# A change to a kernel

A Trainium2 kernel in raw Bass. Each change is traced through the code before it is run; then its result is given, and at the end why.

## The inputs

From the reference program:

~~~python
D_MODEL = 1024
BATCH = 1
SEQ = 256
DEPTH = 2
NORM_EPS = 1e-6
D_FF = 256 * ((8 * D_MODEL // 3 + 255) // 256)
CHUNK = 64
MIX_W = D_MODEL
M_DH = 64
M_W = MIX_W // 4
M_HEADS = M_W // M_DH
R_DH = 64
R_W = MIX_W // 4
R_HEADS = R_W // R_DH
ROPE_BASE = 10000.0
G_DH = 128
G_W = MIX_W - M_W - R_W
G_HEADS = G_W // G_DH
CONV_K = 4
IN_SIZES = (M_W, M_W, M_W, M_W, M_HEADS, M_HEADS,
            R_W, R_W, R_W, R_W,
            G_W, G_W, G_W, G_W, G_HEADS, G_HEADS)
IN_W = sum(IN_SIZES)
D_MIX = D_MODEL
GLA_HEADS = 4
GLA_WIDTH = D_MIX // 2
GLA_DV = GLA_WIDTH // GLA_HEADS
GLA_DK = GLA_DV // 2
GLA_GATE_RANK = 16
GLA_GATE_NORMALIZER = 16.0
SGU_WIDTH = D_MIX - GLA_WIDTH
SGU_GROUPS = 4
SGU_GROUP_DIM = SGU_WIDTH // SGU_GROUPS
SGU_WINDOW = 128
COL_Q = GLA_HEADS * GLA_DK
COL_K = GLA_HEADS * GLA_DK
COL_V = GLA_WIDTH
COL_R = GLA_WIDTH
COL_A = GLA_GATE_RANK
COL_SU = SGU_WIDTH
COL_SV = SGU_WIDTH
PEER_HEADS = 8
PEER_NKEYS = 128
PEER_TOPK = 16
PEER_DQ = 256
def setup_inputs(seed=0):
    out = dict(first_inputs(seed))
    for name, value in second_inputs(seed + 1).items():
        if name != "x":
            out[name + "_2"] = value
    return out
def setup_inputs(seed=0):
    import zlib
    import numpy as np
    out = dict(_drawn_inputs(seed))
    spreads = {}
    factors = {'m_i_bias': 64.0,
     'm_out_norm': 4.452,
     'r_out_norm': 4.469,
     'g_out_norm': 3.413,
     'ffn2_norm': 3.595,
     'b_gate_2': 4.482,
     'gla_norm_g_2': 7.229,
     'sgu_ln_g_2': 7.656,
     'sgu_ln_b_2': 18.335,
     'sgu_b_2': 17.37}
    for name, (base, spread) in spreads.items():
        noise = np.random.default_rng([zlib.crc32(name.encode()), seed]).standard_normal(out[name].shape)
        drawn = base * np.exp(spread * noise) if base else spread * noise
        out[name] = __import__('jax').numpy.asarray(drawn.astype(out[name].dtype))
    for name, factor in factors.items():
        out[name] = (out[name] * factor).astype(out[name].dtype)
    return out
~~~

## The kernel

This version passes the check below. Parts that the changes do not touch are left out, as marked.

~~~python
from contextlib import ExitStack
import numpy as np
import concourse.bass as bass
from concourse import mybir
F32 = mybir.dt.float32
U32 = mybir.dt.uint32
F32R = mybir.dt.float32r
F16 = mybir.dt.float16
ALU = mybir.AluOpType
ACT = mybir.ActivationFunctionType
AX_X = mybir.AxisListType.X
P = 128
D = 1024
T = 256
NB = T // P
DC = D // P
DEPTH = 2
D_FF = 2816
FT = D_FF // P
SBUF_BASE = 16512
RING = 3
SPLIT = 3
NKEYS = 128
TOPK = 16
PH = 8
HK = PH * TOPK
# ... lines 27 to 31 left out
UNITS_BODY = 12
U_FIRST = 92
POOL_LOWS = 18
EXP_AT = (19, 39, 76)
ZEROED = 16
# ... lines 37 to 43 stand in the diff
C_RET, C_COS, C_SIN, C_N1 = 0, 1024, 1088, 1152
P_FFN1, P_MIX, P_FFN2, P_Y, P_CONV = 0, 8, 16, 24, 32
# ... lines 46 to 50 left out
Q_TOK = Q_K1 + 256
Q_N = Q_TOK + 1
# ... lines 53 to 78 left out
    for part, stages in parts:
# ... lines 80 to 86 left out
def build_program(nc, x, stream, consts, consts1, levels, p1, p2, swt, wa, wgu, rows1, rows2, rows3, out):
    ctx = ExitStack()
    with ctx:
        def sem(name):
            return ctx.enter_context(nc.semaphore(name))
# ... lines 92 to 100 stand in the diff
        wsp = at("wsp", place, [P, SPLIT, 2, 1024], F32R)
        place += 4 * SPLIT * 2048
# ... lines 103 to 121 stand in the diff
        topi = at("topi", place + 1024, [P, 2 * PH, TOPK], U32)
        posi = at("posi", place + 3072, [P, PH, TOPK], U32)
# ... lines 124 to 127 left out
        pr2 = at("pr2", place, [P, DEPTH, Q_N])
        place += -(-4 * DEPTH * Q_N // 32) * 32
        st = at("st", place, [P, 32])
        moments = st[:, 24:28].rearrange("p (b s) -> p b s", b=NB)
        gmx = at("gmx", place + 128, [P, PH])
# ... lines 133 to 136 left out
        back = (back0, back1, back23[:, 0, :], back23[:, 1, :])
        assert SBUF_BASE + place + 1248 + 1024 <= nc.sbuf_usable_end and SBUF_BASE >= nc.sbuf_base
        W = [ctx.enter_context(nc.psum_tensor(f"work{i}", [P, 512], F32)) for i in range(4)]
        ACC = [ctx.enter_context(nc.psum_tensor(f"acc{i}", [P, 512], F32)) for i in range(4)]
        ident = cst[:, C_ID:C_ID + 128]
# ... lines 142 to 144 left out
        used = [0]
# ... lines 146 to 232 left out
        used[0] = mark
# ... lines 234 to 249 left out
        sq2 = area(512)
# ... lines 251 to 258 stand in the diff
        slot_loaded = [sem(f"slot_loaded{i}") for i in range(RING)]
        unit_done = sem("unit_done")
# ... lines 261 to 274 left out
        h_back = sem("h_back")
# ... lines 276 to 281 stand in the diff
        zeroed = sem("zeroed")
        scattered = sem("scattered")
        oh_equal = sem("oh_equal")
# ... lines 285 to 291 stand in the diff
        high_done = sem("high_done")
# ... lines 293 to 296 left out
        act_low = sem("act_low")
# ... lines 298 to 301 left out
        def ev(name):
            if name not in named:
                named[name] = sem(name)
            return named[name]
# ... lines 306 to 309 left out
        class Group:
            def __init__(self, part, name):
                self.k, self.j, self.u = BASE[part, name]
            def bank(self, q):
                return W[(self.k + q) % 4]
            def claim(self, pe, q, it=0):
                n = (self.k + q) // 4
                if n > 0:
                    pe.wait_ge(bank_free[(self.k + q) % 4], n + it)
            def ready(self, eng, q):
                eng.wait_ge(job_done, self.j + q + 1)
            def ready_unit(self, eng, i, it=0):
                eng.wait_ge(unit_done, self.u + i + 1 + it)
            def free(self, ins, q):
                ins.then_inc(bank_free[(self.k + q) % 4], 1)
            def freed(self, eng, q, it=0):
                eng.wait_ge(bank_free[(self.k + q) % 4], (self.k + q) // 4 + 1 + it)
            def unit(self, pe, i, it=0):
                n = self.u + i
                pe.wait_ge(low_done, n + 1 + it)
                return wsp[:, n % SPLIT, :, :]
        class Pairs(Group):
            def bank(self, c):
                return W[(self.k + c // 2) % 4][:, T * (c % 2):T * (c % 2) + T]
            def both(self, c):
                return W[(self.k + c // 2) % 4][:, :]
            def free(self, ins, c, n=1):
# ... lines 337 to 344 stand in the diff
            def __call__(self, ins):
# ... lines 346 to 348 left out
        class Splitter:
            def __init__(self, eng, high):
                self.eng, self.high, self.next = eng, high, 0
            def one(self, n, it=0, body=6):
                src, dst = ring[:, n % RING, :], wsp[:, n % SPLIT, :, :]
                if self.high:
                    self.eng.wait_ge(slot_loaded[n % RING], 16 * (n // RING + 1) + (16 * body // RING) * it)
                    if n >= SPLIT:
                        self.eng.wait_ge(unit_done, n - SPLIT + 1 + body * it)
                    self.eng.activation(dst[:, 0, :], src, ACT.Copy).then_inc(high_done, 1)
                else:
                    self.eng.wait_ge(high_done, n + 1 + body * it)
                    self.eng.tensor_tensor(dst[:, 1, :], src, dst[:, 0, :].bitcast(F32), ALU.subtract)\
                        .then_inc(low_done, 1)
            def upto(self, n):
                while self.next <= min(n, UNITS - 1):
                    self.one(self.next)
                    self.next += 1
# ... lines 367 to 381 left out
        def _(sp):
            sp.dma_start(h[:, 0, :], x[0:P, :]).then_inc(x_in[0], 16)
            sp.dma_start(h[:, 1, :], x[P:T, :]).then_inc(x_in[1], 16)
            sp.dma_start(cst[:, :], consts).then_inc(first_in, 16)
            sp.dma_start(pr1[:, :, :], p1.rearrange("l p n -> p l n")).then_inc(first_in, 16)
            for n in range(RING):
                sp.dma_start(ring[:, n, :], stream[n]).then_inc(slot_loaded[n], 16)
            def load(n, it=0, body=0):
                sp.wait_ge(low_done, n - RING + 1 + body * it)
                sp.dma_start(ring[:, n % RING, :], stream[bass.ds(it * body + n, 1)].rearrange("a p n -> p (a n)"))\
                  .then_inc(slot_loaded[n % RING], 16)
            def loads(a, b):
                rounds = (b - a) // RING
                if rounds > 1:
# ... lines 396 to 398 left out
                    a += RING * rounds
                for n in range(a, min(b, UNITS)):
# ... lines 401 to 415 stand in the diff
                U, U2, V = (Group(f"peer{l}", name) for name in ("U", "U2", "V"))
# ... lines 417 to 423 left out
                for q in range(full * UNITS_BODY, NKEYS - 2):
                    load(U.u + ahead + q)
                    if q < U_FIRST:
                        act_out(U, l, q, q)
# ... lines 428 to 434 stand in the diff
                for q in range(NKEYS - 2, NKEYS):
                    act_out(U2, l, q, q - U_FIRST)
                sp.wait_ge(unit_done, V.u)
                second_back(l, 2)
                second_back(l, 3)
# ... lines 440 to 446 stand in the diff
                with sp.Fori(0, full) as it:
                    for q in range(UNITS_BODY):
# ... lines 449 to 455 left out
            for b in range(NB):
                sp.wait_ge(ev("out_ready"), b + 1)
                sp.dma_start(out[P * b:P * b + P, :], h[:, b, :]).then_inc(stored, 16)
            sp.wait_ge(stored, 16 * NB)
        served = [0]
        def serve(pool, a, times=1):
            for _ in range(times):
                served[0] += 1
                pool.wait_ge(ev("square_ready"), served[0])
                pool.tensor_tensor(a, a, mhalf.broadcast_to(a.shape), ALU.pow).then_inc(ev("rsqrt_ready"), 1)
# ... lines 466 to 486 left out
        def _(pool):
            def load_rows(a, b):
                pool.dma_start(rows[:, 0:a.shape[0]], a.partition_broadcast(P)).then_inc(rows_in, 16)
                pool.dma_start(rows[:, 1024:1024 + b.shape[0]], b.partition_broadcast(P)).then_inc(rows_in, 16)
# ... lines 491 to 512 left out
            for l in range(DEPTH):
# ... lines 514 to 538 left out
                pool.dma_start(saved, h).then_inc(h_saved, 16)
                pool.wait_ge(h_saved, 16 * (l + 1))
                U = Group(f"peer{l}", "U")
                first = U.u + 3
                pool.wait_ge(low_done, first)
                with pool.Fori(0, POOL_LOWS // RING) as it:
                    for n in range(first, first + RING):
                        pool.wait_ge(high_done, n + 1 + RING * it)
# ... lines 547 to 553 stand in the diff
                        pool.wait_ge(scattered, ROUND * (PH * l + i))
                    for n in range(TOPK * i, TOPK * i + TOPK):
# ... lines 556 to 568 stand in the diff
        def _(pe):
            PARTS = ((0, 0), (0, 1), (1, 0))
# ... lines 571 to 578 stand in the diff
                    if x is not None:
# ... lines 580 to 583 left out
                mm.then_inc(unit_done, 1)
            def wide_unit(G, i, out_, it=0, x=None):
# ... lines 586 to 593 left out
                mm.then_inc(unit_done, 1)
            def norm_xT(part, src, first, second, busy, between=None):
                G = Pairs(part, "xT")
# ... lines 597 to 603 stand in the diff
                        pe.wait_ge(ev(first[0]), first[1])
                    elif c == DC // 2 and first[0] == "xs_ready":
                        pe.wait_ge(ev(first[0]), first[1] + 1)
                    pe.transpose(G.bank(c)[:, 0:128], src[:, 0, 128 * c:128 * c + 128], ident)
# ... lines 608 to 615 stand in the diff
                    elif c == DC // 2 and second[0] == "xs_ready":
# ... lines 617 to 632 left out
            def down_unit(G, i, act, first, last, it=0):
                w = G.unit(pe, i, it)
                for b in range(NB):
                    order = [(m, n) for n in range(2) for m in range(3)] if last else [(m, n) for m in range(3) for n in range(2)]
                    for m, n in order:
                        pa, pw = PARTS[m]
                        mm = pe.matmul(ACC[2 * b + n][:, :], lhsT=act[:, pa, 128 * b:128 * b + 128],
                                       rhs=w[:, pw, 512 * n:512 * n + 512],
                                       start=(first and m == 0), stop=(last and m == 2))
                        if last and m == 2 and n == 0:
                            mm.then_inc(ev("half_block"), 1)
                    if last and b == 0:
                        mm.then_inc(ev("first_block"), 1)
                mm.then_inc(unit_done, 1)
# ... lines 647 to 1087 left out
            def peer(part, l):
# ... lines 1089 to 1119 left out
                pe.wait_ge(ev("sel_ready"), 3 * (l + 1))
# ... lines 1121 to 1124 left out
                U2 = Group(part, "U2")
                for q in range(U_FIRST, NKEYS):
                    U2.claim(pe, q - U_FIRST)
                    product_unit(U2, q - U_FIRST, U2.bank(q - U_FIRST)[:, 0:T])
                    for g in range(groups_behind(q - 1), groups_behind(q)):
# ... lines 1130 to 1133 left out
                        slot = oh[:, g % OH_SLOTS]
# ... lines 1135 to 1138 left out
                        mm.then_inc(g_done, 1)
                G = Group(part, "V")
                pe.wait_ge(g_moved, GROUPS * (l + 1))
# ... lines 1142 to 1148 stand in the diff
                    for q in range(6):
# ... lines 1150 to 1155 stand in the diff
                mix1(f"mix1{l}", l)
                ffn(f"ffn2{l}", 3 * l + 3, (2 * l + 1) * FT)
# ... lines 1158 to 1161 left out
        def _(act):
            step = Chain(act, act_step)
            split = Splitter(act, True)
            def xsp_highs(part, name, gain, first=0, n=DC, dst=xsp):
                G = Group(part, name)
                for q in range(n):
                    c = first + q
                    G.ready(act, q)
                    act.activation(dst[:, 0, c, :], G.bank(q)[:, 0:T], ACT.Copy,
                                   scale=1.0 if gain is None else gain[:, c:c + 1]).then_inc(xsp_high, 1)
# ... lines 1172 to 1218 left out
                def gate(t, it=0):
                    G.freed(act, 2 * t, it)
                    if tiles + t >= 2:
                        act.wait_ge(prod_done, tiles + t - 1 + 2 * it)
                    act.activation(sil[:, t % 2, :], gsum[:, t % 2, :], ACT.Silu).then_inc(silu_done, 1)
# ... lines 1224 to 1481 left out
            def peer(part, l):
# ... lines 1483 to 1491 left out
                for q in range(4):
                    G.ready(act, q)
                    G.free(act.activation(sc1[:, 512 * q:512 * q + 512], G.bank(q)[:, :], ACT.Copy), q)
                G, U2 = Group(part, "U"), Group(part, "U2")
# ... lines 1496 to 1510 stand in the diff
                exponentials(0, selv[:, 0, 2, 0:HK // 2])
# ... lines 1512 to 1514 left out
                exponentials(2, selv[:, 1, 2, :])
                activate_all(EXP_AT[2], U_FIRST)
# ... lines 1517 to 1554 stand in the diff
            for l in range(DEPTH):
                ffn(f"ffn1{l}", l, P_FFN1, f"ffn2{l - 1}" if l else None, 2 * l * FT)
# ... lines 1557 to 1564 left out
        def _(dve):
            step = Chain(dve, dve_step)
            ts, tt, stt = dve.tensor_scalar, dve.tensor_tensor, dve.scalar_tensor_tensor
# ... lines 1568 to 1605 left out
            def rms(part, gain):
                rms_scale()
                for b in range(NB):
                    scaled()
                    for n in range(2):
                        s = slice(512 * n, 512 * n + 512)
                        ts(xs[:, b, s], h[:, b, s], st[:, 2 + b:3 + b], None, ALU.mult).then_inc(ev("xs_ready"), 1)
# ... lines 1613 to 1620 left out
                    dve.wait_ge(first_in, 32)
# ... lines 1622 to 1634 stand in the diff
                    hs = h[:, b, 512 * n:512 * n + 512]
# ... lines 1636 to 1643 left out
            def add_to_h(part, last, scale_acc, scale_h):
                add_block(0, last, scale_acc, scale_h)
                add_block(1, last, scale_acc, scale_h)
                h_added(dve, part)
            def ffn(part, l, gain, tiles):
# ... lines 1649 to 1665 left out
                def low(t, it=0):
                    dve.wait_ge(prod_done, tiles + t + 1 + 2 * it)
                    dve.wait_ge(act_high, tiles + t + 1 + 2 * it)
                    tt(hsp[:, t % 2, 1, :], prod[:, t % 2, :], hsp[:, t % 2, 0, :].bitcast(F32), ALU.subtract)\
                        .then_inc(act_low, 1)
# ... lines 1671 to 1686 left out
                gate_sum(FT - 1)
                split.upto(G.u + 3 * FT - 1)
# ... lines 1689 to 1695 stand in the diff
                    summed[0] += 1
                    dve.wait_ge(ev("head_sums"), summed[0])
                    ts(ss[:, b, :], ss[:, b, :], 1.0 / d, eps, ALU.mult, ALU.add).then_inc(ev("square_ready"), 1)
# ... lines 1699 to 1707 left out
            def mix1(part, l):
# ... lines 1709 to 1953 left out
                for b in range(NB):
                    summed[0] += 1
                    dve.wait_ge(ev("head_sums"), summed[0])
                    ts(ssq[:, b, :], ssq[:, b, :], 1.0 / 128, EPS1, ALU.mult, ALU.add).then_inc(ev("square_ready"), 1)
# ... lines 1958 to 1967 left out
                ins.then_inc(ev("y_ready"), 1)
# ... lines 1969 to 1975 stand in the diff
                for b in range(NB):
# ... lines 1977 to 1991 left out
                if part is None:
                    dve.memset(st[:, 31:32], 0.0).then_inc(side_free, 1)
# ... lines 1994 to 2018 left out
            def mix2(part, l):
# ... lines 2020 to 2108 left out
                dve.memset(st[:, 31:32], 0.0).then_inc(rows_free, 1)
# ... lines 2110 to 2125 left out
                dve.memset(st[:, 30:31], 0.0).then_inc(ev("y_ready"), 1)
# ... lines 2127 to 2133 stand in the diff
                step(dve.match_replace(tmp, vals[:, 0:8], src, LOWEST))
# ... lines 2135 to 2138 left out
            def peer(part, l):
                split.upto(Group(part, "tt").u + 1)
                x_lows(part, None)
                U = Group(part, "U")
# ... lines 2143 to 2183 left out
                def less_the_first(b, first, n):
                    g3 = by_head(b, first, n)
# ... lines 2186 to 2188 left out
                def gates_of(b, first, n):
                    exps[0] += 1
                    g3 = by_head(b, first, n)
# ... lines 2192 to 2199 stand in the diff
                    step(ts(spots[:, k], selv[:, 0, 0, k], 256.0, pr2[:, l, Q_TOK:Q_TOK + 1], ALU.mult, ALU.add))
# ... lines 2201 to 2212 left out
                dve.wait_ge(low_done, split.next)
# ... lines 2214 to 2219 left out
                dve.memset(st[:, 31:32], 0.0).then_inc(acc_free, 1)
# ... lines 2221 to 2251 left out
                for m in range(2):
# ... lines 2253 to 2258 stand in the diff
                S = Group(part, "selT")
# ... lines 2260 to 2267 left out
                def one_hot(g):
                    n = GROUPS * l + g
                    if g >= OH_SLOTS:
                        dve.wait_ge(g_done, n - OH_SLOTS + 1)
                    slot = oh[:, g % OH_SLOTS]
# ... lines 2273 to 2275 left out
                def gate_parts(g):
                    n = GROUPS * l + g
                    dve.wait_ge(oh_equal, n + 1)
                    slot = oh[:, g % OH_SLOTS]
# ... lines 2280 to 2289 left out
                U2 = Group(part, "U2")
# ... lines 2291 to 2302 stand in the diff
                gate(1)
# ... lines 2304 to 2307 left out
                for q in range(NKEYS - 4, NKEYS):
# ... lines 2309 to 2320 stand in the diff
                    low(j)
# ... lines 2322 to 2328 stand in the diff
            for l in range(DEPTH):
# ... lines 2330 to 2376 left out
    first = {n: u for n, (_, _, u) in BASE.items()}
    def put(part, name, a, i=0, step=1):
# ... lines 2379 to 2399 left out
        for name, at, n in (("ttk", 0, 4), ("ttv", 4, 4), ("ttq0", 8, 2), ("ttq1", 10, 2), ("ttm0", 12, 2), ("ttm1", 14, 2)):
# ... lines 2401 to 2404 left out
        for at, name in ((P_FFN1, "ffn1_norm"), (P_MIX, "mix_norm"), (P_FFN2, "ffn2_norm")):
# ... lines 2406 to 2411 left out
        gates = np.concatenate([s[4], s[5], s[14], s[15]], 1)
# ... lines 2413 to 2433 left out
    rows2 = np.stack([np.stack([v["ln_in_g_2"], v["ln_in_b_2"]])] +
                     [np.stack([v[f"ln{n}_g_2"][l], v[f"ln{n}_b_2"][l]]) for l in range(DEPTH) for n in (1, 2)])
# ... lines 2436 to 2452 left out
~~~

## The check

Each version is built for the chip and then run in the instruction-level simulator with its race detector on. The run must end, and the outputs must be finite and agree with the reference within bounds. A version can fail by a data race, a semaphore race, a deadlock, NaN or inf, wrong values, a read of memory that it has not written, or a refusal by the build. The simulator fills memory that was never written with NaN and refuses most reads of bytes that still belong to an earlier tile. The race detector takes semaphore waits and drains, with what follows from them, as order. Queue order serves between TensorE's matmuls and transposes, except in the row-tile case below; on another engine it does not order a compute instruction's write after an earlier compute instruction's read, whatever the distance. It also counts as data races, when nothing orders them, two engines on one PSUM bank and 32-partition quadrant, reads included; two matmuls from different row tiles of one tiling mode into one bank and quadrant; and two Pool instructions in which different Q7 cores both read or both write the same 16 partitions, the cores being counted from each operand's start partition. A wait on an engine's compute instruction covers its earlier compute instructions. Most reads of SBUF or PSUM bytes last written under another tensor's name are refused, padding included.

## Change 1, to the kernel above

~~~diff
--- before.py
+++ after.py
@@ -37,7 +37,20 @@
 RESTORE_AT = 40
 OH_SLOTS = 3
 GATE_SCALE = 2.0 ** 15
-GROUPS = P // 4
+FETCHED = 64
+TD = T - FETCHED
+KEPT = TD - P
+GROUPS = KEPT // 4
+HALF_K = TOPK // 2
+ROWS = PH * HALF_K
+SLOTS = 7
+ROUNDS = ROWS // SLOTS
+BY_POOL = (1, 3, 5)
+BATCH = 16
+BATCHES = ROWS // BATCH
+SEGMENTS = ((0, 2, 1), (2, 4, 2), (4, 6, 3), (6, 9, 4))
+ROW_AT = (1, 2, 4, 6, 7, 9, 11)
+USES = [len(range(s, ROWS, SLOTS)) for s in range(SLOTS)]
 ROUND = 16 * TOPK
 C_ID, C_TRI, C_ONE, C_IOTA = 0, 128, 256, 384
 C_N = C_IOTA + 128
@@ -92,9 +105,22 @@
         def at(name, place, shape, dt=F32):
             t = nc.alloc_sbuf_tensor_at(name, shape, dt, offset=SBUF_BASE + place)
             return t[tuple(slice(0, n) for n in shape)]
-        arena = at("arena", 0, [P, NKEYS * T])
+        arena = at("arena", 0, [P, NKEYS * TD])
         ysp = at("ysp", 0, [P, 2, 4, T], F32R)
         scratch = at("scratch", 0, [P, NKEYS * T])
+        place = 4 * NKEYS * TD
+        fetched = at("fetched", place, [P, SLOTS, D])
+        place += 4 * SLOTS * D
+        acts = at("acts", place, [P, 4, P])
+        place += 16 * P
+        gidx = at("gidx", place, [P, 2, HK], U32)
+        place += 8 * HK
+        fgate = at("fgate", place, [P, HK])
+        place += 4 * HK
+        coef = at("coef", place, [P, ROWS])
+        place += 4 * ROWS
+        assert place <= 4 * NKEYS * T
+        packed = fetched[:, 0, :]
         place = 4 * NKEYS * T
         ring = at("ring", place, [P, RING, 1024])
         place += 4 * RING * 1024
@@ -103,19 +129,22 @@
         xcs = at("xsp", place, [P, DC, 2, T], F32R)
         xsp = xcs.rearrange("p c s t -> p s c t")
         back23 = at("back23", place, [P, 2, T])
+        row_total = at("row_total", place + 2048, [P, D])
+        row_total2 = at("row_total2", place + 2048 + 4 * D, [P, D])
+        fold = at("fold", place + 2048 + 8 * D, [P, 192])
         place += 16384
         h = at("h", place, [P, NB, D])
         sc1 = at("scores", place, [P, 2048])
         rows = at("rows_sb", place + 8192, [P, 2048])
         oh = at("one_hots", place, [P, OH_SLOTS, 3, 2, NKEYS, 2], F16)
         selT = at("selT", place + 8192 + 4 * 1280, [P, 4, P], F16)
-        acts = at("acts", place + 8192 + 4 * 1536, [P, 4, P])
         hits = at("hits", place + 8192 + 4 * 768, [P, 2048], F16)
         topf2 = at("topf2", place + 8192 + 4 * 1792, [P, 2 * PH, TOPK, 2], F16)
         cst = at("cst", place + 16384, [P, C_N])
         iota2 = at("iota2", place + 16384 + 4 * C_TRI, [P, NKEYS, 2], F16)
         place += 16384 + 4 * C_N
         hsp = at("hsp", place, [P, 2, 2, T], F32R)
+        gsp = at("gsp", place, [P, 2, TD, 2], F32R)
         spots = at("spots", place + 2048, [P, HK], U32)
         back1 = at("back1", place + 4096, [P, T])
         topv = at("topv", place, [P, 2 * PH, TOPK])
@@ -251,8 +280,9 @@
         ssq2 = area(NB, 4)
         bst = area(NB, 6)
         bag = area(NB, 2)
+        assert used[0] <= NKEYS * TD
         qT = arena[:, 0:16 * T].rearrange("p (a t) -> p a t", a=16)
-        gates = arena[:, :].rearrange("p (j t) -> p j t", j=NKEYS)[:, :, P:T]
+        gates = arena[:, :].rearrange("p (j t) -> p j t", j=NKEYS)[:, :, P:TD]
         selv = rows[:, 0:3 * 2 * HK].rearrange("p (b s k) -> p b s k", b=NB, s=3)
         cand = rows[:, 768:1792].rearrange("p (h n) -> p h n", h=PH // 2)
         cand2 = rows[:, 1792:2048]
@@ -276,6 +306,7 @@
         saved = nc.dram_tensor("h_saved_dram", (P, NB, D), F32, kind="Internal").ap()
         second_dram = [nc.dram_tensor(f"second_dram{l}", (NKEYS * P * T, 1), F32, kind="Internal").ap() for l in range(DEPTH)]
         second_rows = [d.rearrange("(j p t) o -> j p (t o)", j=NKEYS, p=P) for d in second_dram]
+        value_rows = stream.rearrange("n p d -> (n p) d")
         row_dram = [nc.dram_tensor(f"row_dram{l}", (4, T), F32, kind="Internal").ap() for l in range(DEPTH)]
         rows_out = sem("rows_out")
         bm_in = sem("bm_in")
@@ -285,7 +316,15 @@
         oh_ready = sem("oh_ready")
         g_done = sem("g_done")
         g_moved = sem("g_moved")
-        acts_out = sem("acts_out")
+        rows_moved = sem("rows_moved")
+        gates_moved = sem("gates_moved")
+        row_in = [sem(f"row_in{i}") for i in range(SLOTS)]
+        elem_in = [sem(f"elem_in{b}") for b in range(BATCHES)]
+        totals_clear = sem("totals_clear")
+        row_scaled = sem("row_scaled")
+        used_dve = sem("used_dve")
+        used_pool = sem("used_pool")
+        packed_out = sem("packed_out")
         acts_slot = [sem(f"acts_slot{i}") for i in range(4)]
         back_in = [sem(f"back_in{i}") for i in range(4)]
         gated = sem("gated")
@@ -337,8 +376,11 @@
                 ins.then_inc(bank_free[(self.k + c // 2) % 4], n)
             def freed(self, eng, c):
                 eng.wait_ge(bank_free[(self.k + c // 2) % 4], (self.k + c // 2) // 4 + 1 + c % 2)
-        def spills(slot):
-            return len([j for j in range(U_FIRST, NKEYS) if j % 4 == slot])
+        SPILLS = NKEYS // 4
+        def by_dve(m):
+            return len([n for n in range(m) if n % SLOTS not in BY_POOL])
+        def by_pool(m):
+            return len([n for n in range(m) if n % SLOTS in BY_POOL])
         class Chain:
             def __init__(self, eng, semaphore):
                 self.eng, self.sem, self.n = eng, semaphore, 0
@@ -401,15 +443,12 @@
                     load(n)
             def act_out(U, l, j, q, it=0):
                 U.freed(sp, q, (UNITS_BODY // 4) * it)
-                if j < U_FIRST:
-                    sp.dma_start(second_rows[l][bass.ds(it * UNITS_BODY + j, 1)][:, :, P:T].rearrange("a p t -> p (a t)"),
-                                 arena[:, bass.ds(it * (UNITS_BODY * T) + j * T + P, P)]).then_inc(acts_out, 16)
-                else:
-                    sp.dma_start(second_rows[l][j][:, P:T], acts[:, j % 4, :]).then_inc(acts_slot[j % 4], 16)
+                sp.dma_start(second_rows[l][bass.ds(it * UNITS_BODY + j, 1)][:, :, P:T].rearrange("a p t -> p (a t)"),
+                             acts[:, j % 4, :]).then_inc(acts_slot[j % 4], 16)
             def second_back(l, j, it=0):
                 if j >= 4:
                     sp.wait_ge(gated, NKEYS * l + j - 3 + it * UNITS_BODY)
-                sp.dma_start(back[j % 4], second_rows[l][bass.ds(it * UNITS_BODY + j, 1)].rearrange("a p t -> p (a t)"))\
+                sp.dma_start(back[j % 4][:, 0:TD], second_rows[l][bass.ds(it * UNITS_BODY + j, 1)][:, :, 0:TD].rearrange("a p t -> p (a t)"))\
                   .then_inc(back_in[j % 4], 16)
             at_unit = RING
             for l in range(DEPTH):
@@ -428,7 +467,8 @@
                     else:
                         act_out(U2, l, q, q - U_FIRST)
                     if q == NKEYS - 6:
-                        sp.wait_ge(acts_out, 16 * U_FIRST * (l + 1))
+                        for s in range(4):
+                            sp.wait_ge(acts_slot[s], 16 * (SPILLS * l + 1))
                         sp.wait_ge(scattered, ROUND * PH * (l + 1))
                         second_back(l, 0)
                         second_back(l, 1)
@@ -440,7 +480,7 @@
                 load(U.u + ahead + NKEYS - 2)
                 load(U.u + ahead + NKEYS - 1)
                 for s in range(4):
-                    sp.wait_ge(acts_slot[s], 16 * (l + 1) * spills(s))
+                    sp.wait_ge(acts_slot[s], 16 * SPILLS * (l + 1))
                 for j in range(4, 7):
                     second_back(l, j)
                 full = (NKEYS - 7) // UNITS_BODY
@@ -547,7 +587,33 @@
                         dst = wsp[:, n % SPLIT, :, :]
                         pool.tensor_tensor(dst[:, 1, :], ring[:, n % RING, :], dst[:, 0, :].bitcast(F32), ALU.subtract)                            .then_inc(low_done, 1)
                 pool.wait_ge(zeroed, 16 * ZEROED * (l + 1))
+                def low_halves(a):
+                    return a.rearrange("p (h k) -> p h k", h=PH)[:, :, 0:HALF_K]
+                def high_halves(a):
+                    return a.rearrange("p (h k) -> p h k", h=PH)[:, :, HALF_K:TOPK]
+                def place_of(m):
+                    return TOPK * (m // HALF_K) + m % HALF_K
+                def fetch(m):
+                    r, k = m % SLOTS, place_of(m)
+                    if m >= SLOTS:
+                        if r in BY_POOL:
+                            pool.wait_ge(used_pool, by_pool(ROWS) * l + by_pool(m - SLOTS + 1))
+                        else:
+                            pool.wait_ge(used_dve, by_dve(ROWS) * l + by_dve(m - SLOTS + 1))
+                    pool.indirect_dma_start(out=fetched[:, r, :], out_offset=None, in_=value_rows,
+                                            in_offset=bass.IndirectOffsetOnAxis(gidx[:, 0, k:k + 1], 0))\
+                        .then_inc(row_in[r], 16)
+                def fetch_act(m):
+                    k = place_of(m)
+                    pool.indirect_dma_start(out=coef[:, m:m + 1], out_offset=None, in_=second_dram[l],
+                                            in_offset=bass.IndirectOffsetOnAxis(gidx[:, 1, k:k + 1], 0))\
+                        .then_inc(elem_in[m // BATCH], 16)
                 for i in range(PH):
+                    if i == PH - 1:
+                        pool.wait_ge(ev("sel_ready"), 3 * (l + 1))
+                        for w in range(2):
+                            pool.dma_start(low_halves(gidx[0:64, w, :]), high_halves(gidx[64:P, w, :])).then_inc(rows_moved, 16)
+                        pool.dma_start(low_halves(fgate[0:64, :]), high_halves(fgate[64:P, :])).then_inc(gates_moved, 16)
                     if i % (PH // 2) == 0:
                         pool.wait_ge(ev("sel_ready"), 3 * l + i // (PH // 2) + 1)
                     if PH * l + i:
@@ -556,13 +622,41 @@
                         pool.indirect_dma_start(out=second_dram[l], in_=selv[:, 0, 2, n:n + 1], in_offset=None,
                                                 out_offset=bass.IndirectOffsetOnAxis(spots[:, n:n + 1], 0),
                                                 compute_op=ALU.add).then_inc(scattered, 16)
-                pool.wait_ge(scattered, ROUND * PH * (l + 1))
-                pool.wait_ge(g_done, GROUPS * (l + 1))
-                pool.wait_ge(gated, NKEYS * l + RESTORE_AT)
-                pool.dma_start(h, saved).then_inc(h_back, 16)
+                pool.wait_ge(rows_moved, 32 * (l + 1))
+                for m in range(SLOTS):
+                    fetch(m)
+                pool.wait_ge(unit_done, Group(f"peer{l}", "V").u)
+                pool.memset(row_total, 0.0)
+                pool.memset(row_total2, 0.0).then_inc(totals_clear, 1)
                 for s in range(4):
-                    pool.wait_ge(acts_slot[s], 16 * (l + 1) * spills(s))
-                load_rows(rows2[2 * l + 2, 0], rows2[2 * l + 2, 1])
+                    pool.wait_ge(acts_slot[s], 16 * SPILLS * (l + 1))
+                for m in range(BATCH):
+                    fetch_act(m)
+                more = BATCH
+                for t in range(ROUNDS):
+                    for r in range(SLOTS):
+                        m = SLOTS * t + r
+                        if r in BY_POOL:
+                            n = by_pool(ROWS) * l + by_pool(m)
+                            pool.wait_ge(row_scaled, n + 1)
+                            pool.wait_ge(totals_clear, l + 1)
+                            if n:
+                                pool.wait_ge(used_pool, n)
+                            pool.tensor_tensor(row_total2, row_total2, fetched[:, r, :], ALU.add).then_inc(used_pool, 1)
+                        if m + SLOTS < ROWS:
+                            fetch(m + SLOTS)
+                        while more < min(ROWS, BATCH + (4 * m + 6) // 3):
+                            fetch_act(more)
+                            more += 1
+                    if t == 3:
+                        pool.wait_ge(scattered, ROUND * PH * (l + 1))
+                        pool.wait_ge(g_done, GROUPS * (l + 1))
+                        pool.wait_ge(gated, NKEYS * l + RESTORE_AT)
+                        pool.dma_start(h, saved).then_inc(h_back, 16)
+                        load_rows(rows2[2 * l + 2, 0], rows2[2 * l + 2, 1])
+                pool.wait_ge(used_dve, by_dve(ROWS) * (l + 1))
+                pool.wait_ge(used_pool, by_pool(ROWS) * (l + 1))
+                pool.tensor_tensor(row_total, row_total, row_total2, ALU.add).then_inc(ev("rows_added"), 1)
                 serve(pool, moments[:, 0, 1:2])
                 serve(pool, moments[:, 1, 1:2])
         @block.tensor
@@ -571,8 +665,8 @@
             def busy_bank(G, q, n):
                 G.claim(pe, q)
                 for _ in range(n):
-                    pe.matmul(G.bank(q)[:, :], lhsT=xsp[:, 0, 6, 0:128],
-                              rhs=xcs[:, 4, :, :].rearrange("p s t -> p (s t)"), start=True, stop=True)
+                    pe.matmul(G.bank(q)[:, :], lhsT=xsp[:, 0, 7, 0:128],
+                              rhs=xcs[:, 7, :, :].rearrange("p s t -> p (s t)"), start=True, stop=True)
             def product_unit(G, i, out_, it=0, x=None):
                 w = G.unit(pe, i, it)
                 for c in range(DC):
@@ -597,7 +691,7 @@
                 for q in range(4):
                     G.claim(pe, q)
                 for _ in range(busy):
-                    pe.matmul(G.both(6), lhsT=xsp[:, 0, 6, 0:128], rhs=xcs[:, 4, :, :].rearrange("p s t -> p (s t)"),
+                    pe.matmul(G.both(6), lhsT=xsp[:, 0, 7, 0:128], rhs=xcs[:, 7, :, :].rearrange("p s t -> p (s t)"),
                               start=True, stop=True)
                 for c in range(DC):
                     if c == 0:
@@ -608,8 +702,8 @@
                 if between is not None:
                     acc_claim(pe, between)
                     for _ in range(6):
-                        pe.matmul(ACC[0][:, :], lhsT=xsp[:, 0, 6, 0:128],
-                                  rhs=xcs[:, 4, :, :].rearrange("p s t -> p (s t)"), start=True, stop=True)
+                        pe.matmul(ACC[0][:, :], lhsT=xsp[:, 0, 7, 0:128],
+                                  rhs=xcs[:, 7, :, :].rearrange("p s t -> p (s t)"), start=True, stop=True)
                 for c in range(DC):
                     if c == 0:
                         pe.wait_ge(ev(second[0]), second[1])
@@ -1142,7 +1236,23 @@
                 def value_unit(i, first, last, it=None):
                     n = 0 if it is None else it
                     pe.wait_ge(act_low, n * 6 + (TILES + NKEYS * l + i + 1))
-                    down_unit(G, i, hsp[:, i % 2, :, :], first, last, 6 * n)
+                    w = G.unit(pe, i, 6 * n)
+                    both = gsp[:, i % 2, :, :].rearrange("p t s -> p (t s)")
+                    act = gsp[:, i % 2, :, :]
+                    for m in range(2):
+                        for n in range(2):
+                            mm = pe.matmul(ACC[2 + n][:, :], lhsT=both[:, 2 * P:2 * TD], rhs=w[:, m, 512 * n:512 * n + 512],
+                                           start=(first and m == 0), stop=(last and m == 1))
+                    if last:
+                        mm.then_inc(ev("packed_done"), 1)
+                    order = [(m, n) for n in range(2) for m in range(3)] if last else [(m, n) for m in range(3) for n in range(2)]
+                    for m, n in order:
+                        pa, pw = PARTS[m]
+                        mm = pe.matmul(ACC[n][:, :], lhsT=act[:, 0:P, pa], rhs=w[:, pw, 512 * n:512 * n + 512],
+                                       start=(first and m == 0), stop=(last and m == 2))
+                        if last and m == 2 and n == 0:
+                            mm.then_inc(ev("half_block"), 1)
+                    mm.then_inc(unit_done, 1)
                 value_unit(0, True, False)
                 value_unit(1, False, False)
                 with pe.Fori(0, 20) as it:
@@ -1150,6 +1260,13 @@
                         value_unit(2 + q, False, False, it)
                 for q in range(122, 128):
                     value_unit(q, False, q == 127)
+                pe.wait_ge(ev("rows_added"), l + 1)
+                for n in range(2):
+                    pe.wait_ge(packed_out, 2 * l + n + 1)
+                    c = slice(512 * n, 512 * n + 512)
+                    pe.matmul(ACC[2 + n][:, :], lhsT=fold[:, 64:192], rhs=row_total[:, c], start=True, stop=False)
+                    mm = pe.matmul(ACC[2 + n][:, :], lhsT=fold[:, 0:P], rhs=packed[:, c], start=False, stop=True)
+                    mm.then_inc(ev("first_block" if n else "half_block"), 1)
             pe.wait_ge(first_in, 32)
             for l in range(DEPTH):
                 ffn(f"ffn1{l}", 3 * l + 1, 2 * l * FT)
@@ -1496,15 +1613,21 @@
                 def activate(q, it=0):
                     split.one(G.u + q + 3, it, UNITS_BODY)
                     G.ready_unit(act, q, it * UNITS_BODY)
-                    G.free(act.activation(arena[:, bass.ds(it * (UNITS_BODY * T) + q * T, T)], G.bank(q)[:, 0:T], ACT.Gelu), q)
+                    if q >= 4:
+                        act.wait_ge(acts_slot[q % 4], 16 * (SPILLS * l + q // 4) + (4 * UNITS_BODY) * it)
+                    act.activation(arena[:, bass.ds(it * (UNITS_BODY * TD) + q * TD, P)], G.bank(q)[:, 0:P], ACT.Gelu)
+                    G.free(act.activation(acts[:, q % 4, :], G.bank(q)[:, P:T], ACT.Gelu), q)
                 def exponentials(n, g):
                     act.wait_ge(ev("smx_ready"), 3 * l + n + 1)
                     act.activation(g, g, ACT.Exp).then_inc(ev("smx_exp"), 1)
                 def activate_all(first, last):
                     rounds = (last - first) // UNITS_BODY
-                    with act.Fori(0, rounds) as it:
-                        for q in range(first, first + UNITS_BODY):
-                            activate(q, it)
+                    if rounds > 1:
+                        with act.Fori(0, rounds) as it:
+                            for q in range(first, first + UNITS_BODY):
+                                activate(q, it)
+                    else:
+                        rounds = 0
                     for q in range(first + rounds * UNITS_BODY, last):
                         activate(q)
                 activate_all(0, EXP_AT[0])
@@ -1517,38 +1640,53 @@
                 split.next = G.u + U_FIRST + 3
                 V = Group(part, "V")
                 def stage(j, it=0):
-                    act.wait_ge(gated, it * 6 + (NKEYS * l + j + 1))
+                    act.wait_ge(gated, it * 12 + (NKEYS * l + j + 1))
                     if j >= 2:
-                        V.ready_unit(act, j - 2, it * 6)
-                    act.activation(hsp[:, j % 2, 0, :], arena[:, bass.ds(it * (6 * T) + j * T, T)], ACT.Copy)\
+                        V.ready_unit(act, j - 2, it * 12)
+                    act.activation(gsp[:, j % 2, :, 0], arena[:, bass.ds(it * (12 * TD) + j * TD, TD)], ACT.Copy)\
                        .then_inc(act_high, 1)
+                def scale_row(m, it=0):
+                    r = m % SLOTS
+                    act.wait_ge(row_in[r], 16 * (USES[r] * l + m // SLOTS + 1) + 16 * it)
+                    act.activation(fetched[:, r, :], fetched[:, r, :], ACT.Copy, scale=coef[:, bass.ds(it * SLOTS + m, 1)])\
+                       .then_inc(row_scaled, 1)
                 for q in range(U_FIRST, NKEYS):
                     i = q - U_FIRST
                     split.upto(G.u + q + 3)
                     U2.ready_unit(act, i)
-                    if i >= 4:
-                        act.wait_ge(acts_slot[q % 4], 16 * (spills(q % 4) * l + i // 4))
-                    act.activation(arena[:, q * T:q * T + P], U2.bank(i)[:, 0:P], ACT.Gelu)
+                    act.wait_ge(acts_slot[q % 4], 16 * (SPILLS * l + q // 4))
+                    act.activation(arena[:, q * TD:q * TD + P], U2.bank(i)[:, 0:P], ACT.Gelu)
                     U2.free(act.activation(acts[:, q % 4, :], U2.bank(i)[:, P:T], ACT.Gelu), i)
                     if q == NKEYS - 2:
                         stage(0)
                     for g in range(groups_behind(q - 1), groups_behind(q)):
-                        if g == 0:
-                            act.wait_ge(acts_out, 16 * U_FIRST * (l + 1))
                         act.wait_ge(g_done, GROUPS * l + g + 1)
                         act.activation(gates[:, :, 4 * g:4 * g + 4],
                                        ACC[g % 4][:, :].rearrange("p (t j) -> p j t", t=4), ACT.Copy,
                                        scale=1.0 / GATE_SCALE).then_inc(g_moved, 1)
                 stage(1)
                 G = V
-                with act.Fori(0, 20) as it:
-                    for j in range(2, 8):
-                        stage(j, it)
-                        split.one(G.u + j + 1, it)
+                split.next = G.u + 3
+                for j in range(2, 14):
+                    stage(j)
+                    split.upto(G.u + j + 1)
+                for first, last, batches in SEGMENTS:
+                    act.wait_ge(ev("coef_ready"), BATCHES * l + batches)
+                    with act.Fori(0, last - first) as it:
+                        for j in range(12):
+                            k = 14 + 12 * first + j
+                            stage(k, it)
+                            split.one(G.u + k + 1, it, 12)
+                            if j in ROW_AT and ROW_AT.index(j) in BY_POOL:
+                                scale_row(SLOTS * first + ROW_AT.index(j), it)
                 split.next = G.u + 123
                 for j in range(122, 128):
                     stage(j)
                     split.upto(G.u + j + 1)
+                act.wait_ge(ev("packed_done"), l + 1)
+                act.wait_ge(used_dve, by_dve(ROWS) * (l + 1))
+                for n in range(2):
+                    act.activation(packed[:, 512 * n:512 * n + 512], ACC[2 + n][:, :], ACT.Copy).then_inc(packed_out, 1)
                 split.upto(G.u + 129)
                 ln_squares()
             yg = pr2[:, :, Q_GAIN:Q_GAIN + 8]
@@ -1622,13 +1760,13 @@
                 x_lows(part, gain)
             blocks = [0]
             def add_block(b, last, scale_acc, scale_h, sums=False):
-                G, i = last
+                G, i, folded = last
                 if b == 0:
                     blocks[0] += 1
                 for n in range(2):
                     if n == 0:
                         dve.wait_ge(ev("half_block"), NB * (blocks[0] - 1) + b + 1)
-                    elif b == 0:
+                    elif (b == 0) != folded:
                         dve.wait_ge(ev("first_block"), blocks[0])
                     else:
                         G.ready_unit(dve, i)
@@ -1689,7 +1827,7 @@
                 up(FT - 1)
                 low(FT - 1)
                 split.upto(G.u + 3 * FT)
-                add_to_h(part, (G, 3 * FT - 1), 0.5, 1.0)
+                add_to_h(part, (G, 3 * FT - 1, False), 0.5, 1.0)
             summed = [0]
             def head_norms(G, q, d, eps, dst, gate, buf, ss):
                 for b in range(NB):
@@ -1969,7 +2107,7 @@
                 split.upto(Group(part, "wout0").u + 4)
                 xsp_lows(part, "yT1", pr1[:, l, P_Y:P_Y + 8], 4, 4)
                 split.upto(Group(part, "wout1").u + 4)
-                add_to_h(part, (Group(part, "wout1"), 3), 1.0, 1.0)
+                add_to_h(part, (Group(part, "wout1"), 3, False), 1.0, 1.0)
             normed = [0]
             def layer_norm(n, part=None, last=None):
                 normed[0] += 1
@@ -2127,7 +2265,7 @@
                 split.upto(K.u + 21)
                 xsp_lows(part, "yT1", yg[:, l, :], 4, 4)
                 split.upto(Group(part, "wout").u + DC)
-                layer_norm(3 * l + 2, part, (Group(part, "wout"), DC - 1))
+                layer_norm(3 * l + 2, part, (Group(part, "wout"), DC - 1, False))
             def top16(vals, idx, src, tmp, between=None):
                 step(dve.max(vals[:, 0:8], src))
                 step(dve.max_index(idx[:, 0:8], vals[:, 0:8], src))
@@ -2192,8 +2330,35 @@
                     dve.wait_ge(ev("smx_exp"), exps[0])
                     step(dve.tensor_reduce(gmx[:, 0:n], g3, AX_X, ALU.add))
                     step(dve.reciprocal(gmx[:, 0:n], gmx[:, 0:n]))
-                    tt(g3, g3, gmx[:, 0:n].unsqueeze(2).broadcast_to([P, n, TOPK]), ALU.mult)\
-                        .then_inc(ev("sel_ready"), 1)
+                    by = gmx[:, 0:n].unsqueeze(2).broadcast_to([P, n, TOPK])
+                    if b:
+                        step(tt(fgate.rearrange("p (h k) -> p h k", h=n), g3, by, ALU.mult))
+                    tt(g3, g3, by, ALU.mult).then_inc(ev("sel_ready"), 1)
+                def rows_of():
+                    e = cand2[:, 0:HK]
+                    step(stt(e, selv[:, 1, 1, :], 128.0, selv[:, 1, 0, :], ALU.mult, ALU.add))
+                    step(ts(gidx[:, 0, :], e, float(P * Group(part, "V").u), None, ALU.add))
+                    step(ts(e, e, 0.5, 256.0, ALU.add, ALU.mult))
+                    step(ts(gidx[:, 1, :], e, pr2[:, l, Q_TOK:Q_TOK + 1], None, ALU.add))
+                def coefficients(b):
+                    m = slice(BATCH * b, BATCH * (b + 1))
+                    if b == 0:
+                        dve.wait_ge(gates_moved, 16 * (l + 1))
+                    dve.wait_ge(elem_in[b], 16 * BATCH * (l + 1))
+                    c = coef[:, m].rearrange("p (h k) -> p h k", k=HALF_K)
+                    heads = BATCH // HALF_K
+                    g = fgate.rearrange("p (h k) -> p h k", k=TOPK)[:, heads * b:heads * (b + 1), 0:HALF_K]
+                    step(tt(c, c, g, ALU.mult))
+                    dve.memset(st[:, 31:32], 0.0).then_inc(ev("coef_ready"), 1)
+                def add_row(m, it=0):
+                    r = m % SLOTS
+                    n = by_dve(ROWS) * l + by_dve(m)
+                    per_round = SLOTS - len(BY_POOL)
+                    dve.wait_ge(row_in[r], 16 * (USES[r] * l + m // SLOTS + 1) + 16 * it)
+                    if n:
+                        dve.wait_ge(used_dve, n + per_round * it)
+                    stt(row_total, fetched[:, r, :], coef[:, bass.ds(it * SLOTS + m, 1)], row_total, ALU.mult, ALU.add)\
+                        .then_inc(used_dve, 1)
                 def spots_of(first, n):
                     k = slice(TOPK * first, TOPK * (first + n))
                     step(stt(selv[:, 0, 0, k], selv[:, 0, 1, k], 128.0, selv[:, 0, 0, k], ALU.mult, ALU.add))
@@ -2253,6 +2418,7 @@
                     low_next()
                     look_up(1, 0, PH, m, low_next)
                 less_the_first(1, 0, PH)
+                rows_of()
                 low_next(3)
                 gates_of(1, 0, PH)
                 split.upto(U.u + U_FIRST + 1)
@@ -2291,12 +2457,12 @@
                 V = Group(part, "V")
                 def gate(j, it=0):
                     dve.wait_ge(back_in[j % 4], 16 * (NKEYS // 4) * l + 16 * (j // 4 + 1) + 48 * it)
-                    a = arena[:, bass.ds(it * (12 * T) + j * T, T)]
-                    tt(a, a, back[j % 4], ALU.mult).then_inc(gated, 1)
+                    a = arena[:, bass.ds(it * (12 * TD) + j * TD, TD)]
+                    tt(a, a, back[j % 4][:, 0:TD], ALU.mult).then_inc(gated, 1)
                 def low(j, it=0):
                     dve.wait_ge(act_high, it * 12 + (TILES + NKEYS * l + j + 1))
-                    tt(hsp[:, j % 2, 1, :], arena[:, bass.ds(it * (12 * T) + j * T, T)],
-                       hsp[:, j % 2, 0, :].bitcast(F32), ALU.subtract).then_inc(act_low, 1)
+                    tt(gsp[:, j % 2, :, 1], arena[:, bass.ds(it * (12 * TD) + j * TD, TD)],
+                       gsp[:, j % 2, :, 0].bitcast(F32), ALU.subtract).then_inc(act_low, 1)
                 dve.wait_ge(g_moved, GROUPS * (l + 1))
                 gate(0)
                 split.upto(V.u - 1)
@@ -2309,12 +2475,28 @@
                     U2.freed(dve, q - U_FIRST)
                 split.upto(V.u + 2)
                 gate(2)
-                with dve.Fori(0, 10) as it:
-                    for j in range(2, 14):
-                        gate(j + 1, it)
-                        low(j, it)
-                        split.one(V.u + j + 1, it, 12)
+                for j in range(2, 14):
+                    gate(j + 1)
+                    low(j)
+                    split.upto(V.u + j + 1)
+                    if j == 4:
+                        step(dve.memset(fold, 0.0))
+                        turns = ident.rearrange("p (t s) -> p t s", s=2)
+                        step(tt(fold[:, 0:64], turns[:, :, 0], turns[:, :, 1], ALU.add))
+                        step(tt(fold[:, 128:192], ident[:, 0:64], ident[:, 64:128], ALU.add))
+                dve.wait_ge(totals_clear, l + 1)
+                for first, last, batches in SEGMENTS:
+                    coefficients(batches - 1)
+                    with dve.Fori(0, last - first) as it:
+                        for j in range(12):
+                            k = 14 + 12 * first + j
+                            gate(k + 1, it)
+                            low(k, it)
+                            split.one(V.u + k + 1, it, 12)
+                            if j in ROW_AT and ROW_AT.index(j) not in BY_POOL:
+                                add_row(SLOTS * first + ROW_AT.index(j), it)
                 split.next = V.u + 123
+                add_row(ROWS - 1)
                 for j in range(122, 128):
                     if j + 1 < NKEYS:
                         gate(j + 1)
@@ -2322,7 +2504,7 @@
                     split.upto(V.u + j + 1)
                 dve.wait_ge(h_back, 16 * (l + 1))
                 dve.memset(st[:, 31:32], 0.0).then_inc(side_free, 1)
-                layer_norm(3 * l + 3, part, (V, NKEYS - 1))
+                layer_norm(3 * l + 3, part, (V, NKEYS - 1, True))
             yg = pr2[:, :, Q_GAIN:Q_GAIN + 8]
             for b in range(NB):
                 dve.wait_ge(x_in[b], 16)
~~~

### Trace

1. Hunks in order.
- Constants: TD = 192, KEPT = 64, GROUPS = 16, HALF_K = 8, ROWS = 64, SLOTS = 7, ROUNDS = 9, BATCHES = 4, USES = [10, 9, 9, 9, 9, 9, 9].
- `arena` shrinks; `fetched`, `acts`, `gidx`, `fgate`, `coef` follow it, inside `scratch`; `packed` is slot 0.
- `row_total`, `row_total2`, `fold` lie over `xsp`; `gsp` over `hsp`.
- `gates` narrows; `value_rows`; new semaphores; `acts_out` goes; SPILLS = 32.
- SP: every unit spills from `acts`; `second_back` reads 0:TD.
- Pool: index moves, gathers, adds, `h` restore moved.
- PE: busy matmuls read chunk 7; new `value_unit`; fold matmuls into ACC[2], ACC[3].
- ACT: `activate`, `stage`, `scale_row`, `packed` copies.
- DVE: `folded`, `rows_of`, `coefficients`, `add_row`, `fold`.

2. Space. `arena` is 98304 bytes; 28672 + 2048 + 1024 + 512 + 256 brings `place` to 130816, under 131072. In the 16384-byte `xsp` region: `back23` 0:2048, `row_total` 2048:6144, `row_total2` 6144:10240, `fold` 10240:11008. Chunk c of `xcs` is bytes 2048c onward, so chunk 7 (14336:16384) keeps its name, which explains the busy matmuls. `gsp` is 3072 bytes and overlaps `spots` at 2048; `gsp[:, 1]` (1536:3072) is written in `stage(1)`, behind `gated`, `back_in`, and SP's wait on `scattered`. `qT` needs 4096 of 24576 columns. The value of `used[0]` is set in lines left out.

3. Does ACT overwrite `acts[q % 4]` before its spill ends? For q ≥ 4 it waits for `16 * (SPILLS * l + q // 4) + 48 * it`: q = 4 gives 16, q = 91 gives 352, which is the count of earlier spills of that slot. For q < 4 of layer 1, SP's and Pool's waits for 16 · 32 in layer 0 stand upstream. `activate_all(0, 19)` has rounds = 1 and unrolls; (19, 39) and (76, 92) likewise; (39, 76) loops three rounds from q = 39, all above 4. SP's own loop over `full` is left out. One DMA is in flight per slot, so the counts are exact.

4. Do `second_back` reads of columns P:TD follow the spill of row j? At `q == NKEYS - 6` SP waits each slot for `16 * (SPILLS * l + 1)`. By then SP has issued about 30 spills per slot. It has waited `U2.freed` for q = 122, an ACT instruction behind ACT's waits on `acts_slot`, so rows 0 to 3 are known landed through that chain, and rows 4 onward come after the full `16 * SPILLS * (l + 1)` wait. The low wait value is already exceeded and ordered, so different increments cannot meet it. After the multiply, `a[:, P:TD]` is gates times activations; the gates are covered by `dve.wait_ge(g_moved, ...)`.

5. Is the zero fill of `second_dram` in conflict? The spill writes P:T, the scatter uses `spots` for block 0. The fill lines are left out.

6. Slot reuse in `fetched`. `fetch(m)` for m ≥ 7 waits for the count including row m − 7: m = 7, r = 0, `used_dve` ≥ by_dve(1) = 1; m = 8, `used_pool` ≥ 1; m = 63, by_dve(57) = 33. Row 63 is fetched at m = 56 and added by `add_row(ROWS - 1)`, which waits `row_in[0]` ≥ 16 · 10 and `used_dve` ≥ 36; by_dve(64) = 37, by_pool = 27. The first seven fetches write bytes under `scratch`; they follow `sel_ready`, late in the peer part, after the mixing stages.

7. Deadlock over batches? Batch 1 (elements 16 to 31) must be issued before round 2. `more` reaches 16 + (4m + 6) // 3: m = 11 gives 32, m = 23 gives 48, m = 35 gives 64. Segments start at rows 14, 28, 42, so each batch is issued in time. The `t == 3` block waits `gated` ≥ 40; round 3 covers k = 50 to 61, so it is met. ACT and DVE couple through `gated`, `act_high`, `high_done`; row r of round t waits only on round t − 1. No cycle appears.

8. Reads of `coef`. ACT waits `coef_ready`, raised by a memset after `step(tt(c, c, g, ...))`. Segment rows: 0:14 need batch 0, 14:28 batch 1, 28:42 batch 2, 42:63 batch 3; each is covered. The index `bass.ds(it * SLOTS + m, 1)` is a register offset. While `fetch_act` DMAs write later columns, ACT reads earlier ones; the bytes are disjoint. DVE's `add_row` follows the `step`, provided it waits, as its other uses imply. `scale_row` writes in place after `row_in`; Pool adds after `row_scaled`.

9. The fold: partitions 0:64 take the high halves of tokens 64:128 of block 1, partitions 64:128 hold their low halves. `fold[:, 64:192]` has zeros in 0:64 and, in column 64 + j, rows j and 64 + j: correct. `both[:, 256:384]` interleaves high and low of 64 tokens; `fold[:, 0:64]` sums pairs. `fold` is written at j == 4, after `gated` work that follows the end of U2 on PE through `U2.freed` for the last four units; PE reads it behind `rows_added`, behind `used_dve`. The memsets of the totals wait `unit_done` ≥ V.u.

10. `gates_of` with b = 1: `step(tt(fgate, g3, by))` reads `g3`, and the wait of `step` precedes the in-place write. `rows_of` writes `cand2[:, 0:HK]` after `look_up` and `less_the_first`, whose lines are left out. The index `(e + 0.5) * 256 + tok` gives 256e + 128 + p, inside P:T, with e = 128 · sel1 + sel0, the form `spots_of` uses. `gidx[64:P]` and `fgate` are read after `sel_ready` ≥ 3(l + 1). In layer 1 their rewrite follows layer 0's gathers via `row_in` and `elem_in` waits.

11. Waits removed or moved in Pool's tail. The `h` restore keeps `scattered`, `g_done`, `gated`. `h` shares bytes with `sc1`, and `oh` starts at `rows`. `load_rows` writes `rows[:, 0:2048]`, over `selv`, `selT`, `oh`. Readers: the scatter (`scattered`), PE (`g_done`), DVE's one-hot work (before `gated`). `acts` has left `rows`. Covered.

12. ACC banks. ACT's `gates` copies read ACC before `g_moved`, which PE waits. `packed` copies wait `packed_done`; PE then rewrites ACC[2 + n] after `packed_out` ≥ 2l + n + 1. ACT reads ACC[3] while PE writes ACC[2]: different banks. ACT's write of `packed` waits `used_dve` = 37. Event counts: `half_block` twice (ACC[0], then ACC[2]), `first_block` once (ACC[3]); with `folded`, b = 0, n = 1 waits `ready_unit`, and b = 1, n = 1 waits `first_block`. They match. `ln_squares` serves block 0 on ACT, with Pool's `serve` after `rows_added`; PE's fold needs neither.

13. Pool neighbours. The two memsets use the same cores on the same partitions. The adds to `row_total2` chain on `used_pool`; the first waits `totals_clear`. The final add waits both counters. In layer 1 the memsets follow PE's layer 0 reads through `unit_done`.

14. Legality. Stride-2 float32r `lhsT` and stride-2 writes to `gsp`, and plain fp32 fold matmuls: the Trainium skill does not say whether strided float32r weights are refused. DVE inputs start on the same partition. `packed_out`, `row_in`, `elem_in` add about 17 semaphores; the total is not formable. Dropping the low-times-low term or keeping it changes little.

15. No fault follows from the printed lines. The riskiest access is the gather into `fetched`, closed by the `used_dve` and `used_pool` waits in `fetch`. Remaining doubt lies in build limits and in left-out lines that used T or GROUPS, such as `groups_behind`. The forecast is a pass.

Verdict before the run: it passes the check (chance of passing: 57 in 100).

### Result

The version passed the check. It also gave the right result on a Trainium2 chip.

## Why change 1 passed

A near version read memory that it had not written, or went out of bounds:

~~~text
RuntimeError: Attempt to read data for sbuf tensor xsp_59 (id: 16) accessed memory that's potentially conflicting with
  - row_total2_62 (line 106, 
~~~

From that version to this one:

~~~diff
--- before.py
+++ after.py
@@ -666,6 +666,6 @@
                 G.claim(pe, q)
                 for _ in range(n):
-                    pe.matmul(G.bank(q)[:, :], lhsT=xsp[:, 0, 6, 0:128],
-                              rhs=xcs[:, 4, :, :].rearrange("p s t -> p (s t)"), start=True, stop=True)
+                    pe.matmul(G.bank(q)[:, :], lhsT=xsp[:, 0, 7, 0:128],
+                              rhs=xcs[:, 7, :, :].rearrange("p s t -> p (s t)"), start=True, stop=True)
             def product_unit(G, i, out_, it=0, x=None):
                 w = G.unit(pe, i, it)
@@ -692,5 +692,5 @@
                     G.claim(pe, q)
                 for _ in range(busy):
-                    pe.matmul(G.both(6), lhsT=xsp[:, 0, 6, 0:128], rhs=xcs[:, 4, :, :].rearrange("p s t -> p (s t)"),
+                    pe.matmul(G.both(6), lhsT=xsp[:, 0, 7, 0:128], rhs=xcs[:, 7, :, :].rearrange("p s t -> p (s t)"),
                               start=True, stop=True)
                 for c in range(DC):
@@ -703,6 +703,6 @@
                     acc_claim(pe, between)
                     for _ in range(6):
-                        pe.matmul(ACC[0][:, :], lhsT=xsp[:, 0, 6, 0:128],
-                                  rhs=xcs[:, 4, :, :].rearrange("p s t -> p (s t)"), start=True, stop=True)
+                        pe.matmul(ACC[0][:, :], lhsT=xsp[:, 0, 7, 0:128],
+                                  rhs=xcs[:, 7, :, :].rearrange("p s t -> p (s t)"), start=True, stop=True)
                 for c in range(DC):
                     if c == 0:
~~~

The new tensors over the `xsp` region are the most fragile place. That region is 16384 bytes, and chunk c of `xcs` is bytes 2048c to 2048c + 2048. The peer stage writes `back23` at 0:2048, `row_total` at 2048:6144, `row_total2` at 6144:10240 and `fold` at 10240:11008.

The busy matmuls in `norm_xT` read `xcs` before the next transposed input is copied in; `busy_bank` reads the same operands, and its call sites are not printed. In the near version `rhs=xcs[:, 4, :, :]` reads bytes 8192:10240, last written as `row_total2`; this matches the message, which names `xsp_59` against `row_total2_62`. The rule comes from the check: most reads of bytes last written under another tensor's name are refused. The message does not name the instruction; it is likely a `norm_xT` busy matmul after the first peer stage.

This version reads `xcs[:, 7, :, :]`, bytes 14336:16384, beyond `fold`, so the bytes keep their name. The old `lhsT=xsp[:, 0, 6, 0:128]` starts at 12288 and was already clear. In the original kernel chunk 4 was safe because only `back23` overlaid the region, on chunk 0.

The busy results are likely overwritten unread, so the near version would likely do no harm on a chip (not run).

The trace in hindsight. The forecast was right. Step 2 decided it: it laid out the overlays up to 11008 and saw that chunk 7 "keeps its name". It treated this briefly, and step 15 named the `fetched` gather as riskiest instead.

Step 11 is false in "`oh` starts at `rows`": `oh` is placed at `place`, where `h` and `sc1` start, and its 9216 bytes cover all of `h` and the first 1024 bytes of `rows`. The conclusion stands, because the waits on `g_done` and `gated` precede both the `h` restore and `load_rows`.

Step 7 overstates in "row r of round t waits only on round t − 1": `add_row` also waits `used_dve` for the DVE row before it, and Pool's add waits `row_scaled` for its own row and `used_pool` for the Pool row before it. No cycle follows from these waits. Step 14 miscounts: `packed_out`, `row_in` and `elem_in` are 12 semaphores; the diff declares 18, names three new events (`packed_done`, `rows_added`, `coef_ready`) and drops `acts_out`.

Steps 3, 5 and 10 rested on left-out lines; step 8 assumed that `step` waits. The result settles the doubts on strided float32r `lhsT`, the semaphore total, `used[0]` and `groups_behind`.

To carry over. When a change places new tensors over an existing SBUF region, list their byte ranges and test every remaining read under the old name against them, including filler matmuls whose results are discarded.
